# A change to a kernel

A Trainium2 kernel in raw Bass. Each change is traced through the code before it is run; then its result is given, and at the end why.

## The inputs

From the reference program:

~~~python
D_MODEL = 1024
BATCH = 1
SEQ = 256
DEPTH = 2
ATTN_GROUPS = ((128, 1), (512, 4), (2048, 16))
N_GROUPS = 3
ATTN_HEADS = 8
ATTN_HEAD_DIM = 128
ATTN_WIDTH = ATTN_HEADS * ATTN_HEAD_DIM
RET_HEADS = 4
RET_KEY_DIM = 256
RET_VAL_DIM = 512
RET_QK_WIDTH = RET_HEADS * RET_KEY_DIM
RET_V_WIDTH = RET_HEADS * RET_VAL_DIM
RET_CHUNK = 128
ROPE_BASE = 10000.0
D_FF = 2816
CONV_WIDTH = 3
PLE_DIM = 256
MAX_POS_OFFSET = 4096
IN_SIZES = (N_GROUPS * 3 * ATTN_WIDTH, RET_QK_WIDTH, RET_QK_WIDTH, RET_V_WIDTH, RET_V_WIDTH, D_MODEL, D_MODEL)
N_IN = sum(IN_SIZES)
DN_ALPHA = (2 * DEPTH) ** 0.25
DN_BETA = (8 * DEPTH) ** -0.25
LN_EPS = 1e-5
GN_EPS = 1e-6
kernel_name = 'hybrid_dilated_attn_retention_convffn_deepnorm'
_drawn_inputs = setup_inputs
def setup_inputs(seed: int = 0) -> dict:
    key = jax.random.key(seed)
    ks = jax.random.split(key, 20)
    f32 = jnp.float32
    def nrm(k, shape, scale):
        return jax.random.normal(k, shape, f32) * scale
    x = nrm(ks[0], (BATCH, SEQ, D_MODEL), 1.0)
    p = nrm(ks[1], (DEPTH, BATCH, SEQ, PLE_DIM), 1.0)
    offset = jax.random.randint(ks[2], (BATCH, 1), 0, MAX_POS_OFFSET, dtype=jnp.int32)
    positions = offset + jnp.arange(SEQ, dtype=jnp.int32)[None, :]
    w_in = nrm(ks[3], (DEPTH, D_MODEL, N_IN), D_MODEL ** -0.5)
    w_attn_proj = nrm(ks[4], (DEPTH, ATTN_WIDTH, D_MODEL), ATTN_WIDTH ** -0.5)
    w_ret_proj = nrm(ks[5], (DEPTH, RET_V_WIDTH, D_MODEL), RET_V_WIDTH ** -0.5)
    ret_gn_g = 1.0 + nrm(ks[6], (DEPTH, RET_V_WIDTH), 0.02)
    ret_gn_b = nrm(ks[7], (DEPTH, RET_V_WIDTH), 0.02)
    w_out = nrm(ks[8], (DEPTH, D_MODEL, D_MODEL), D_MODEL ** -0.5 * DN_BETA)
    ln1_g = 1.0 + nrm(ks[9], (DEPTH, D_MODEL), 0.02)
    ln1_b = nrm(ks[10], (DEPTH, D_MODEL), 0.02)
    w_up = nrm(ks[11], (DEPTH, D_MODEL, 2 * D_FF), D_MODEL ** -0.5)
    conv_w = nrm(ks[12], (DEPTH, CONV_WIDTH, 2 * D_FF), CONV_WIDTH ** -0.5)
    conv_b = nrm(ks[13], (DEPTH, 2 * D_FF), 0.02)
    w_down = nrm(ks[14], (DEPTH, D_FF, D_MODEL), D_FF ** -0.5 * DN_BETA)
    w_ple_gate = nrm(ks[15], (DEPTH, D_MODEL, D_MODEL), D_MODEL ** -0.5)
    w_ple_proj = nrm(ks[16], (DEPTH, PLE_DIM, D_MODEL), PLE_DIM ** -0.5 * DN_BETA)
    ln2_g = 1.0 + nrm(ks[17], (DEPTH, D_MODEL), 0.02)
    ln2_b = nrm(ks[18], (DEPTH, D_MODEL), 0.02)
    return {'x': x, 'p': p, 'positions': positions, 'w_in': w_in, 'w_attn_proj': w_attn_proj, 'w_ret_proj': w_ret_proj, 'ret_gn_g': ret_gn_g, 'ret_gn_b': ret_gn_b, 'w_out': w_out, 'ln1_g': ln1_g, 'ln1_b': ln1_b, 'w_up': w_up, 'conv_w': conv_w, 'conv_b': conv_b, 'w_down': w_down, 'w_ple_gate': w_ple_gate, 'w_ple_proj': w_ple_proj, 'ln2_g': ln2_g, 'ln2_b': ln2_b}
def setup_inputs(seed=0):
    import zlib
    import numpy as np
    out = dict(_drawn_inputs(seed))
    spreads = {}
    factors = {'ret_gn_g': 8.0, 'ret_gn_b': 8.0, 'conv_b': 6.12}
    for name, (base, spread) in spreads.items():
        noise = np.random.default_rng([zlib.crc32(name.encode()), seed]).standard_normal(out[name].shape)
        drawn = base * np.exp(spread * noise) if base else spread * noise
        out[name] = __import__('jax').numpy.asarray(drawn.astype(out[name].dtype))
    for name, factor in factors.items():
        out[name] = (out[name] * factor).astype(out[name].dtype)
    return out
~~~

## The kernel

This version passes the check below. Parts that the changes do not touch are left out, as marked.

~~~python
from contextlib import ExitStack
import concourse.bass as bass
import numpy as np
from concourse import mybir
F32 = mybir.dt.float32
F32R = mybir.dt.float32r
I32 = mybir.dt.int32
ACT = mybir.ActivationFunctionType
ALU = mybir.AluOpType
AX = mybir.AxisListType
P = 128
D = 1024
SEQ = 256
DEPTH = 2
TT = SEQ // P
KT = D // P
# ... lines 17 to 24 left out
LN_EPS = 1e-5
# ... lines 26 to 29 left out
CH = 256
CE = KT * CH
RING = 3
RQ0 = NG * 3 * D
RK0, RV0, RG0 = RQ0 + D, RQ0 + 2 * D, RQ0 + 4 * D
GA0, GR0 = RQ0 + 6 * D, RQ0 + 7 * D
NJ = 4
# ... lines 37 to 67 left out
def program(nc, x, xT, positions, w_in, w_attn_proj, w_ret_proj, w_out, w_up, w_down,
            w_ple_gate, ple_operands, ln_rows, feature_params, constants, out):
    prob_blocks = nc.dram_tensor("prob_blocks", (2, TT * 4, P, P), F32)
    ret_blocks = nc.dram_tensor("ret_blocks", (TT * 4, P, P), F32)
    ctx = ExitStack()
    with ctx:
        def sb(name, shape, dt=F32):
            return ctx.enter_context(nc.sbuf_tensor(name, shape, dt))
        def sem(name):
            return ctx.enter_context(nc.semaphore(name))
# ... lines 78 to 80 left out
        X = sb("X", [P, TT, D])
        xT_both = sb("xT_both", [P, KT, 2, SEQ], F32R)
        attn = sb("attn", [P, HEADS, 2, SEQ], F32R)
        ret = sb("ret", [P, 16, 2, SEQ], F32R)
        mid_hi = sb("mid_hi", [P, 3, 2, SEQ], F32R)
        mid_lo = sb("mid_lo", [P, 3, 2, SEQ], F32R)
# ... lines 87 to 90 left out
        stat = sb("stat", [P, 96])
# ... lines 92 to 100 left out
        xT_hi, xT_lo = xT_both[:, :, 0, :], xT_both[:, :, 1, :]
# ... lines 102 to 105 left out
        rv_hi = mid_hi[:, 0:2, :, :].rearrange("p s k t -> p (s k t)").rearrange("p (t n) -> p t n", t=TT)
        rv_lo = mid_lo[:, 0:2, :, :].rearrange("p s k t -> p (s k t)").rearrange("p (t n) -> p t n", t=TT)
        zero_r = mid_hi[:, 2, :, :].rearrange("p k t -> p (k t)")
        decayed_hi = mid_hi[:, 2, :, :].rearrange("p k t -> p (k t)")[:, 0:384]
        decayed_lo = mid_lo[:, 2, :, :].rearrange("p k t -> p (k t)")[:, 0:384]
        probT = view(0, (2, TT, 512))
        prob_flat = [view(a * TT * 512, (TT * 512,)) for a in range(2)]
# ... lines 113 to 131 left out
        ln_gb = view(0, (2, D))
        Y = view(2048, (TT, D))
        ple = view(4096, (TT, D))
# ... lines 135 to 144 left out
        mask = const[:, CC_MASK:CC_DEC].rearrange("p (t k) -> p t k", t=TT)
        decay = const[:, CC_DEC:CC_ID].rearrange("p (h k) -> p h k", h=RH)
        ident = const[:, CC_ID:CC_ID + P]
        st_gn = stat[:, 0:12]
        mv_gn = stat[:, 12:16].rearrange("p (t s) -> p t s", t=TT)
        ve_gn = stat[:, 16:18]
        rs_gn = stat[:, 18:20]
        st_ln = stat[:, 20:44].rearrange("p (t s) -> p t s", t=TT)
        mv_ln = stat[:, 44:48].rearrange("p (t s) -> p t s", t=TT)
        ve_ln = stat[:, 48:50]
        rs_ln = stat[:, 50:52]
        neg_max = [stat[:, 52 + 26 * a:54 + 26 * a] for a in range(2)]
        row_sum = [stat[:, 54 + 26 * a:56 + 26 * a] for a in range(2)]
        row_inv = [stat[:, 56 + 26 * a:58 + 26 * a] for a in range(2)]
        row_max = [stat[:, 58 + 26 * a:60 + 26 * a] for a in range(2)]
        half_neg = stat[:, 60:62]
        pair = [ctx.enter_context(nc.psum_tensor(f"bank{i}", [P, 2, 512], F32)) for i in range(2)]
        bank = [pair[i // 2][:, i % 2, :] for i in range(4)]
        acc = [ctx.enter_context(nc.psum_tensor(f"acc{i}", [P, 512], F32)) for i in range(4)]
# ... lines 164 to 183 left out
        prob_written = [sem(f"prob_written{a}") for a in range(2)]
        probT_in = [sem(f"probT_in{a}") for a in range(2)]
# ... lines 186 to 198 left out
        acc_part_done = sem("acc_part_done")
        ln_sum, ln_stats, ln_mean_var, ln_var_eps, ln_rstd, ln_by_g = (sem(n) for n in (
            "ln_sum", "ln_stats", "ln_mean_var", "ln_var_eps", "ln_rstd", "ln_by_g"))
# ... lines 202 to 211 left out
        def pair_of(c):
            return c % 2 if c < 11 else c - 13
# ... lines 214 to 216 left out
        def slot(l, c):
# ... lines 218 to 221 left out
        def _(sp):
            def load(l, g, c, src, width=CE):
                s = slot(l, c)
# ... lines 225 to 227 left out
                sp.wait_ge(lo_ready, g + c + 1)
                sp.dma_start(dst, src).then_inc(raw_loaded[s], 16)
# ... lines 230 to 232 left out
            def rows(l, r):
                sp.dma_start(ln_gb, ln_rows[l:l + 1, 2 * r * D:2 * (r + 1) * D].rearrange("l n -> (l n)")
                             .partition_broadcast(P).rearrange("p (r n) -> p r n", r=2)).then_inc(rows_in, 16)
            def x_tile(t):
                sp.dma_start(X[:, t, :], x[t * P:(t + 1) * P, :]).then_inc(x_in[t], 16)
            def blocks_out(dst, src, written):
                sp.dma_start(dst.rearrange("b p k -> p b k"), src.rearrange("p (b k) -> p b k", k=P)).then_inc(written, 16)
            def blocks_in(dst, src, landed):
                for n in range(4):
                    v = slice(n * 32, (n + 1) * 32)
                    sp.dma_start(dst[v, :].rearrange("p (b r) -> p b r", r=32),
                                 src[:, :, v].rearrange("b (i p) r -> p (b i) r", p=32)).then_inc(landed, 16)
            def prob_out(a, it):
                sp.wait_ge(prob_turned, 2 * it + a + 1)
                blocks_out(prob_blocks[a, :, :, :], prob_flat[a], prob_written[a])
            def prob_in(a, it):
                sp.wait_ge(prob_written[a], 16 * (it + 1))
                blocks_in(prob_flat[a], prob_blocks[a, :, :, :], probT_in[a])
            def ret_out(it):
                sp.wait_ge(ret_turned, it + 1)
                blocks_out(ret_blocks[:, :, :], ret_t_flat, ret_written)
            def ret_in(it):
                sp.wait_ge(ret_written, 16 * (it + 1))
                blocks_in(ret_y_flat, ret_blocks[:, :, :], ret_yT_in)
            def turned_blocks(it, c):
                if c == 1:
                    prob_out(0, it)
                    prob_out(1, it)
                if c == 2:
                    prob_in(0, it)
                    prob_in(1, it)
                if c == 4:
                    ret_out(it)
                    ret_in(it)
            def mixer_loads(l, j, c_from):
                rv, v0, v12, g01 = VALUES
                cols = [None] * C_MIX
                for u in range(2):
                    cols[rv + u] = j * RV + RV0 + u * CH
                    cols[v12 + u] = j * CH + (3 * (u + 1 if slot(l, v12) < RING - 1 else 2 - u) + 2) * D
                    cols[g01[u]] = j * RV + RG0 + u * CH
                cols[v0] = j * CH + 2 * D
                for i in range(6):
                    cols[3 + i] = j * CH + (3 * (i // 2) + i % 2) * D
                cols[9] = j * CH + RQ0
                cols[10] = j * CH + RK0
                for c in range(c_from, C_MIX):
                    load(l, l * C_LAYER + j * C_MIX, c, part(w_in, l, 0, KT, cols[c], CH))
                    if not l and not j and c == 7:
                        sp.dma_start(const[:, 0:CC_ID], constants[:, 0:CC_ID]).then_inc(const_in, 16)
                        for i in range(DEPTH):
                            sp.dma_start(feat[:, i, :], feature_params[i, :, :]).then_inc(feat_in, 16)
                    if j:
                        turned_blocks(l * NJ + j - 1, c)
            for q in range(4):
                sp.dma_start(raw[:, 0, q * CE // 4:(q + 1) * CE // 4].rearrange("p (k n) -> p k n", k=2),
                             part(w_in, 0, 2 * q, 2, 2 * D, CH)).then_inc(first_loaded[q] if q < 3 else raw_loaded[0], 16)
            sp.dma_start(xT_raw[:, 6:KT, :], xT[6 * P:KT * P, :].rearrange("(k p) t -> p k t", p=P)).then_inc(xT_in[3], 16)
            for l in range(DEPTH):
                L0 = l * C_LAYER
                if l == 0:
                    sp.dma_start(raw[:, 1, 0:CE // 2].rearrange("p (k n) -> p k n", k=4),
                                 part(w_in, 0, 0, 4, RV0, CH)).then_inc(first_loaded[3], 16)
                    sp.dma_start(raw[:, 1, CE // 2:CE].rearrange("p (k n) -> p k n", k=4),
                                 part(w_in, 0, 4, 4, RV0, CH)).then_inc(raw_loaded[1], 16)
                    sp.dma_start(raw[:, 2, 0:CE // 2].rearrange("p (k n) -> p k n", k=4),
                                 part(w_in, 0, 0, 4, RV0 + CH, CH)).then_inc(first_loaded[4], 16)
                    sp.dma_start(raw[:, 2, CE // 2:CE].rearrange("p (k n) -> p k n", k=4),
                                 part(w_in, 0, 4, 4, RV0 + CH, CH)).then_inc(raw_loaded[2], 16)
                    load(l, 0, 3, part(w_in, 0, 0, KT, 0, CH))
                    sp.dma_start(const[:, CC_ID:NCC], constants[:, CC_ID:NCC]).then_inc(ident_in, 16)
                    sp.dma_start(sinT[:, :].bitcast(I32), positions.rearrange("a t -> (a t)").partition_broadcast(P))\
                      .then_inc(angle_in, 16)
                    load(l, 0, 4, part(w_in, 0, 0, KT, D, CH))
# ... lines 307 to 322 left out
                for j in range(NJ - 2):
                    g = L0 + C_MERGE + j * 6
                    load(l, g, 5, part(w_in, l, 0, KT, j * CH + GA0 + CH, CH))
                    load(l, g, 6, part(w_out, l, j * 2, 2, 0, D))
# ... lines 327 to 333 left out
                sp.wait_ge(ret_lo_ready, (l + 1) * NJ)
                sp.wait_ge(attn_lo_ready, (l + 1) * 2 * NJ + 2)
                rows(l, 0)
# ... lines 337 to 339 left out
                load(l, g, C_PLE - 2, part(w_out, l, 2 * NJ - 4, 2, 0, D))
                load(l, g, C_PLE - 1, part(w_out, l, 2 * NJ - 2, 2, 0, D))
# ... lines 342 to 345 left out
                sp.wait_ge(chunk_done, L0 + C_PLE + RING)
                sp.dma_start(last_raw.rearrange("p (k n) -> p k n", k=2), part(w_down, l, 2 * NF - 2, 2, 0, D))\
# ... lines 348 to 350 left out
                with sp.Fori(0, NF - 3) as i:
                    g = sp.snap(L0 + C_MLP + i * 3)
                    load(l, g, 2, part(w_up, l, 0, KT, i * CH + CH, CH))
                    load(l, g, 3, part(w_up, l, 0, KT, i * CH + D_FF + CH, CH))
                    load(l, g, 4, part(w_down, l, i * 2, 2, 0, D))
                g = L0
                sp.wait_ge(x_rows, 4 * (2 * l + 1))
                rows(l, 1)
# ... lines 359 to 361 left out
                for i in range(2):
                    load(l, g, TAIL + 4 + i, part(w_down, l, 2 * (NF - 3 + i), 2, 0, D))
            for t in range(TT):
                for h in range(2):
                    v = slice(h * 512, (h + 1) * 512)
                    sp.wait_ge(x_rows, 4 * (2 * DEPTH - 1) + 2 * t + h + 1)
                    sp.dma_start(out[t * P:(t + 1) * P, v], X[:, t, v]).then_inc(stored, 16)
            sp.wait_ge(stored, 16 * 2 * TT)
        @block.scalar
        def _(act):
            def value(e):
                return e if isinstance(e, int) else act.snap(e)
            def to_hi(l, g, r, c):
                s = slot(l, c)
# ... lines 376 to 384 left out
            def x_high(m, t):
                for h in range(2):
                    act.wait_ge(lnT_done, (m - 1) * 4 + 2 * t + h + 1)
                    nc.scalar.activation(xT_hi[:, 4 * h:4 * h + 4, t * P:(t + 1) * P],
                                         acc[2 * t + h][:, :].rearrange("p (k t) -> p k t", k=4),
# ... lines 390 to 393 left out
                for k in range(4):
                    ins = nc.scalar.activation(ret_t[:, k, :].rearrange("p (t q) -> p t q", t=TT), ret_yT[:, :, k, :],
                                               ACT.Identity, scale=feat[:, l, j * 4 + PC_GG + k:j * 4 + PC_GG + k + 1],
                                               bias=feat[:, l, j * 4 + PC_GB + k:j * 4 + PC_GB + k + 1])
                ins.then_inc(ret_affine, 1)
            def ret_high(j, done):
                act.wait_ge(ret_gated, done)
                nc.scalar.activation(ret_hi[:, j * 4:j * 4 + 4, :], ret_t, ACT.Copy).then_inc(ret_hi_ready, 1)
            def finish_attn(j, done):
                for a in range(2):
                    act.wait_ge(pv_done, done * 2 - 1 + a)
                    nc.scalar.activation(attn_hi[:, j * 2 + a, :].rearrange("p (m r) -> p r m", r=2),
                                         acc[a][:, 0:SEQ].rearrange("p (r m) -> p r m", r=2),
                                         ACT.Copy).then_inc(attn_hi_ready, 1)
            def mid_high(n, slot=0):
                act.wait_ge(mid_ready, n)
                nc.scalar.activation(mid_hi[:, slot, :, :], mid, ACT.Copy).then_inc(mid_hi_ready, 1)
# ... lines 411 to 413 left out
            def mixer(l, j):
# ... lines 415 to 430 left out
                def near_high(i):
                    b = 2 * pair_of(3 + i)
                    act.wait_ge(bank_read[b], l * USES[b] + j * len(BANK_READERS[b]) + reads_before(b, 4 + i) + 1)
                    nc.scalar.activation(near_hi[:, i, :, :], qk[:, i, :, :], ACT.Copy).then_inc(near_hi_ready, 1)
                for c in range(C_MIX):
# ... lines 436 to 446 left out
                    if c in (rv, rv + 1):
# ... lines 448 to 453 left out
                        else:
                            if t == 0:
                                act.wait_ge(tile_done, tiles + 1)
                            else:
                                act.wait_ge(chunk_done, g + c + 1 + RING)
                            nc.scalar.activation(rv_hi[:, t, :], bank[bank_of(c)][:, :], ACT.Copy).then_inc(rv_hi_ready, 1)
                    if j and c == 0:
                        gates_silu(l, j)
                    if c == v0:
                        copy_out(g, c, bank_of(c), att_v0[:, it % 2, :, :])
                    if c in PAIRED:
                        if c < 9:
                            dst = qk[:, c - 3, :, :]
                        elif c < 11:
                            dst = roped[:, c - 9, :, :]
                        else:
                            dst = silu[:, 2 * (c - 13):2 * (c - 13) + 2, :]
                        act.wait_ge(chunk_done, g + c + 1 + RING)
                        nc.scalar.activation(dst, pair[pair_of(c)][:, :, SEQ:2 * SEQ], ACT.Copy,
# ... lines 473 to 492 left out
            def quarter_to_hi(c, q):
# ... lines 494 to 497 left out
                v = slice(q * CE // 4, (q + 1) * CE // 4)
# ... lines 499 to 507 left out
            for l in range(DEPTH):
# ... lines 509 to 523 left out
                    nc.scalar.activation(prod_sum[:, u, :, :], pair[u][:, :, SEQ:2 * SEQ], ACT.Copy).then_inc(merge_low, 1)
                nm = l * (NJ + NF)
                c0 = C_MERGE
                for c in range(5):
                    if c == 2:
                        finish_attn(NJ - 1, (l + 1) * NJ)
                    to_hi(l, L0, R0, c0 + c + 2)
                    if c == 0:
                        gates_silu(l, NJ)
                        gate_low(c0, 0, 0)
                    if c == 1:
                        gate_sigmoid(0, 0)
                        gate_low(c0 + 1, 0, 1)
                        ret_by_group(l, NJ - 1, (l + 1) * NJ)
                        ret_high(NJ - 1, (l + 1) * NJ)
                    if c == 2:
                        act.wait_ge(ret_lo_ready, (l + 1) * NJ)
                        gate_sigmoid(0, 1)
# ... lines 542 to 575 left out
                mid_high(nm + NJ, slot=1)
# ... lines 577 to 641 left out
                def steady(g, r, i, first=False):
                    n = value(nm + i + 1)
                    if not first:
# ... lines 645 to 653 left out
                steady(L0 + C_MLP, R0 + 16 * C_MLP // RING, 0, first=True)
# ... lines 655 to 669 left out
                mid_high(n + 1, slot=1)
# ... lines 671 to 677 left out
                mid_high(n + 2, slot=2)
# ... lines 679 to 686 left out
        def _(dve):
            def value(e):
                return e if isinstance(e, int) else dve.snap(e)
            def to_lo(l, g, c):
                dve.wait_ge(hi_ready, g + c + 1)
                s = slot(l, c)
                nc.vector.tensor_tensor(w_lo[:, s, :], raw[:, s, :], w_hi[:, s, :].bitcast(F32),
                                        ALU.subtract).then_inc(lo_ready, 1)
            def pieces_to_lo(l, g, c):
                dve.wait_ge(hi_ready, g + c + 1)
                s = slot(l, c)
                for q in range(4):
                    v = slice(q * CE // 4, (q + 1) * CE // 4)
                    nc.vector.tensor_tensor(w_lo[:, s, v], raw[:, s, v], w_hi[:, s, v].bitcast(F32),
                                            ALU.subtract).then_inc(piece_lo_ready if q < 3 else lo_ready, 1)
            def count_side_lo(ready, n):
                dve.wait_ge(ready, n)
                nc.vector.memset(stat[:, 76:77], 0.0).then_inc(lo_ready, 1)
            def mid_low(n, slot):
                dve.wait_ge(mid_hi_ready, n)
                nc.vector.tensor_tensor(mid_lo[:, slot, :, :], mid, mid_hi[:, slot, :, :].bitcast(F32),
                                        ALU.subtract).then_inc(mid_lo_ready, 1)
            def summed(n, q):
                t, h = q // 2, q % 2
                v = (slice(None), t, slice(h * 512, (h + 1) * 512))
                if q == 3 and n % 2 == 0:
                    dve.wait_ge(chunk_done, n // 2 * C_LAYER + C_PLE + RING)
                else:
                    dve.wait_ge(acc_part_done, 7 * (n // 2) + 3 * (n % 2) + q + 1)
                if n % 2:
                    nc.vector.tensor_tensor(Y[v], X[v], acc[q][:, :], ALU.add).then_inc(ln_sum, 1)
                else:
                    nc.vector.scalar_tensor_tensor(out=Y[v], in0=X[v], scalar=ALPHA, in1=acc[q][:, :],
                                                   op0=ALU.mult, op1=ALU.add).then_inc(ln_sum, 1)
                dve.wait_ge(ln_sum, n * 4 + q + 1)
                ins = nc.vector.bn_stats(st_ln[:, t, h * 6:(h + 1) * 6], Y[v])
                if h:
                    ins.then_inc(ln_stats, 1)
            def mean_and_variance(n, t):
                dve.wait_ge(ln_stats, n * TT + t + 1)
                nc.vector.bn_aggr(mv_ln[:, t, :], st_ln[:, t, :]).then_inc(ln_mean_var, 1)
                dve.wait_ge(ln_mean_var, n * TT + t + 1)
                nc.vector.tensor_scalar(ve_ln[:, t:t + 1], mv_ln[:, t, 1:2], LN_EPS, None, ALU.add)\
                  .then_inc(ln_var_eps, 1)
            def rows(n, t):
                dve.wait_ge(rows_in, 16 * (n + 1))
                for h in range(2):
                    v = (slice(None), t, slice(h * 512, (h + 1) * 512))
                    nc.vector.scalar_tensor_tensor(out=Y[v], in0=Y[v], scalar=mv_ln[:, t, 0:1],
                                                   in1=ln_gb[:, 0, h * 512:(h + 1) * 512],
                                                   op0=ALU.subtract, op1=ALU.mult).then_inc(ln_by_g, 1)
                dve.wait_ge(ln_rstd, n * TT + t + 1)
                for h in range(2):
                    v = (slice(None), t, slice(h * 512, (h + 1) * 512))
                    dve.wait_ge(ln_by_g, n * 4 + 2 * t + h + 1)
                    nc.vector.scalar_tensor_tensor(out=X[v], in0=Y[v], scalar=rs_ln[:, t:t + 1],
                                                   in1=ln_gb[:, 1, h * 512:(h + 1) * 512],
                                                   op0=ALU.mult, op1=ALU.add).then_inc(x_rows, 1)
            def x_low(m, t):
                for h in range(2):
                    dve.wait_ge(xT_hi_ready, m * 4 + 2 * t + h + 1)
                    v = (slice(None), slice(4 * h, 4 * h + 4), slice(t * P, (t + 1) * P))
                    nc.vector.tensor_tensor(xT_lo[v], acc[2 * t + h][:, :].rearrange("p (k t) -> p k t", k=4),
                                            xT_hi[v].bitcast(F32), ALU.subtract).then_inc(xT_lo_ready, 1)
            nc.vector.memset(zero_r.bitcast(F32), 0.0).then_inc(zeros_set, 1)
            nc.vector.memset(stat[:, 64:65], 0.0).then_inc(lo_ready, RING)
            nc.vector.memset(stat[:, 65:66], 0.0).then_inc(chunk_done, RING)
            for b in range(4):
                nc.vector.memset(stat[:, 66 + b:67 + b], 0.0).then_inc(bank_read[b], 1)
            nc.vector.memset(stat[:, 70:71], 0.0).then_inc(attn_lo_ready, 2)
            nc.vector.memset(stat[:, 71:72], 0.0).then_inc(ret_affine, 1)
            nc.vector.memset(stat[:, 72:73], 0.0).then_inc(ret_hi_ready, 1)
# ... lines 759 to 764 left out
            def angle_turns():
# ... lines 766 to 769 left out
                angle(nc.vector.tensor_scalar(turns, ang, 1.0 / TWO_PI, ROUND, ALU.mult, ALU.add))
                angle(nc.vector.tensor_scalar(turns, turns, ROUND, None, ALU.subtract))
            def angle_remainders():
                for part_of_2pi in (C1, C2, C3):
                    angle(nc.vector.scalar_tensor_tensor(out=ang, in0=turns, scalar=-part_of_2pi, in1=ang,
                                                         op0=ALU.mult, op1=ALU.add))
# ... lines 776 to 778 left out
                angle(nc.vector.tensor_scalar(cosT[:, :], turns, -1.0, TWO_PI / 4, ALU.mult, ALU.add))
            def quarter_to_lo(c, q):
# ... lines 781 to 784 left out
                v = slice(q * CE // 4, (q + 1) * CE // 4)
                nc.vector.tensor_tensor(w_lo[:, c, v], raw[:, c, v], w_hi[:, c, v].bitcast(F32),
                                        ALU.subtract).then_inc(first_lo if q < 3 else lo_ready, 1)
            for q in range(4):
                quarter_to_lo(0, q)
                dve.wait_ge(xT_hi_ready, q + 1)
                v = (slice(None), slice(2 * q, 2 * q + 2))
# ... lines 792 to 804 left out
            def finish_attn(j, done):
                for a in range(2):
                    dve.wait_ge(attn_hi_ready, done * 2 - 1 + a)
                    nc.vector.tensor_tensor(attn_lo[:, j * 2 + a, :].rearrange("p (m r) -> p r m", r=2),
                                            acc[a][:, 0:SEQ].rearrange("p (r m) -> p r m", r=2),
# ... lines 810 to 815 left out
            def mixer(l, j):
# ... lines 817 to 821 left out
                def high_part(c, dst, scale):
                    b = 2 * pair_of(c)
                    dve.wait_ge(mix_low, it * len(PAIRED) + PAIRED.index(c) + 1)
                    nc.vector.scalar_tensor_tensor(out=dst, in0=pair[pair_of(c)][:, :, 0:SEQ], scalar=scale, in1=dst,
                                                   op0=ALU.mult, op1=ALU.add).then_inc(bank_read[b], 1)
# ... lines 827 to 830 left out
                def rotate(i):
                    b = 2 * pair_of(9 + i)
# ... lines 833 to 845 left out
                    nc.vector.tensor_tensor(roped[:, i, 1, :], rope_s[:, 0, :], rope_c[:, 1, :], ALU.add)\
# ... lines 847 to 849 left out
                def mask_scores(a):
# ... lines 851 to 855 left out
                    for t in range(TT):
                        ins = nc.vector.tensor_tensor(prob[a][:, t, :], acc[2 * a + t][:, :], mask[:, t, :], ALU.add)
                    ins.then_inc(scores_masked, 1)
                def scores_max(a):
                    dve.wait_ge(scores_masked, it2 + a + 1)
                    nc.vector.reduce_max(row_max[a], prob[a], AX.X).then_inc(row_max_ready, 1)
# ... lines 862 to 871 left out
                def turn_prob(a):
                    dve.wait_ge(prob_ready, it2 + a + 1)
                    nc.vector.transpose(prob_flat[a], prob[a].rearrange("p t k -> p (t k)")).then_inc(prob_turned, 1)
# ... lines 875 to 882 left out
                def group_stats():
# ... lines 884 to 893 left out
                    nc.vector.tensor_scalar(ve_gn, mv_gn[:, :, 1], GN_EPS, None, ALU.add).then_inc(gn_var_eps, 1)
# ... lines 895 to 949 left out
            for l in range(DEPTH):
# ... lines 951 to 965 left out
                def merge(j, nm, slot=0):
# ... lines 967 to 977 left out
                    nc.vector.tensor_tensor(mid, prod_r.rearrange("p (a b) -> p a b", a=2),
                                            prod_a.rearrange("p (a b) -> p a b", a=2), ALU.add).then_inc(mid_ready, 1)
# ... lines 980 to 1015 left out
                merge(j, nm + NJ, slot=1)
# ... lines 1017 to 1020 left out
                summed(n2, 0)
                summed(n2, 1)
                mean_and_variance(n2, 0)
                rows(n2, 0)
                to_lo(l, L0, C_PLE + 1)
                summed(n2, 2)
                x_low(n2 + 1, 0)
                summed(n2, 3)
                mean_and_variance(n2, 1)
                rows(n2, 1)
# ... lines 1031 to 1035 left out
                for j in range(NJ):
# ... lines 1037 to 1041 left out
                    part = (slice(None), slice(None), slice(j * CH, (j + 1) * CH))
                    by = ple_sig.rearrange("p (t n) -> p t n", t=TT)
                    if j >= 2:
                        part, by = (slice(None), j - 2, slice(2 * CH, 4 * CH)), ple_sig
                    v, x = ple[part], X[part]
                    nc.vector.tensor_tensor(v, v, by, ALU.mult).then_inc(ple_ready, 1)
                    dve.wait_ge(ple_ready, l * NJ + j + 1)
                    nc.vector.scalar_tensor_tensor(out=x, in0=x, scalar=ALPHA, in1=v,
                                                   op0=ALU.mult, op1=ALU.add).then_inc(residual_ready, 1)
# ... lines 1051 to 1055 left out
                def up_sum(half, i):
                    dve.wait_ge(up_low, value(2 * i + (l * (2 * NF - 1) + half + 1)))
                    v = hpad[:, 2 * half:2 * half + 2, 2:2 + SEQ]
                    nc.vector.tensor_tensor(v, pair[half][:, :, 0:SEQ], v, ALU.add).then_inc(bank_read[2 * half], 1)
                def taps(half, i, whole=False):
# ... lines 1061 to 1065 left out
                    for tap in (1, 0):
                        for b in range(2):
                            blk = half * (NB // 2) + b
                            ins = nc.vector.scalar_tensor_tensor(
                                out=conv[:, 2 * half + b, :], in0=hpad[:, 2 * half + b, tap:tap + SEQ],
                                scalar=feat[:, l, bass.ds(i * 2 + (PC_CW + tap * NB + blk), 1)],
                                in1=conv[:, 2 * half + b, :], op0=ALU.mult, op1=ALU.add)
# ... lines 1073 to 1089 left out
                def steady(g, i, first=False):
                    gated(value(l * NF + i))
                    if not first:
# ... lines 1093 to 1100 left out
                steady(L0 + C_MLP, 0, first=True)
# ... lines 1102 to 1125 left out
                if l < DEPTH - 1:
                    g = L0 + C_LAYER
                    to_lo(l + 1, g, 0)
                    summed(n, 0)
                    summed(n, 1)
                    mean_and_variance(n, 0)
                    rows(n, 0)
                    to_lo(l + 1, g, 1)
                    x_low(n + 1, 0)
                    summed(n, 2)
                    summed(n, 3)
                    mean_and_variance(n, 1)
                    rows(n, 1)
                    count_side_lo(next_lo_ready, l + 1)
                    x_low(n + 1, 1)
                else:
                    for t in range(TT):
                        summed(n, 2 * t)
                        summed(n, 2 * t + 1)
                        mean_and_variance(n, t)
                        rows(n, t)
        @block.gpsimd
        def _(pool):
            nc.gpsimd.memset(half_neg, -0.5).then_inc(exponent_set, 1)
            pool.wait_ge(exponent_set, 1)
            def to_side_lo(l, g, c):
                pool.wait_ge(hi_ready, g + c + 1)
                s = slot(l, c)
                for q in range(4):
                    v = slice(q * CE // 4, (q + 1) * CE // 4)
                    nc.gpsimd.tensor_tensor(w_lo[:, s, v], raw[:, s, v], w_hi[:, s, v].bitcast(F32),
                                            ALU.subtract).then_inc(side_lo_ready, 1)
            def to_next_lo(l, g, c):
                pool.wait_ge(hi_ready, g + c + 1)
                s = slot(l, c)
                nc.gpsimd.tensor_tensor(w_lo[:, s, :], raw[:, s, :], w_hi[:, s, :].bitcast(F32),
                                        ALU.subtract).then_inc(next_lo_ready, 1)
            def rstd(n, t):
                pool.wait_ge(ln_var_eps, n * TT + t + 1)
                nc.gpsimd.tensor_tensor(rs_ln[:, t:t + 1], ve_ln[:, t:t + 1], half_neg[:, 0:1], ALU.pow)\
# ... lines 1166 to 1194 left out
        def _(pe):
# ... lines 1196 to 1198 left out
            def split_product(dst, st_hi, st_lo, mv_hi, mv_lo, start, stop):
                mm(dst, st_hi, mv_hi, start=start, stop=False)
                mm(dst, st_hi, mv_lo, start=False, stop=False)
                return mm(dst, st_lo, mv_hi, start=False, stop=stop)
# ... lines 1203 to 1206 left out
            def both_parts(l, g, c, p, src, k0=0, first=True, last=True, ks=range(KT), low_first=False, more=False):
                hi, lo = w_hi[:, slot(l, c), :], w_lo[:, slot(l, c), :]
                if low_first:
                    weights_ready(g, c)
                    for m in range(2):
                        for k in range(KT):
                            o = k * CH + m * P
                            mm(pair[p][:, m, SEQ:2 * SEQ], lo[:, o:o + P], src[:, k0 + k, 0, :],
                               start=first and k == 0, stop=k == KT - 1)
                    for m in range(2):
                        for k in range(KT):
                            o = k * CH + m * P
                            ins = mm(pair[p][:, m, :], hi[:, o:o + P], src[:, k0 + k, :, :].rearrange("p a t -> p (a t)"),
                                     start=False, stop=False, skip_group_check=True)
                    ins.then_inc(chunk_done, 1)
                    return
                if ks[0] == 0:
                    high_weights_ready(g, c)
                for m in range(2):
                    for k in ks:
                        o = k * CH + m * P
                        mm(pair[p][:, m, :], hi[:, o:o + P], src[:, k0 + k, :, :].rearrange("p a t -> p (a t)"),
                           start=first and k == 0, stop=False, skip_group_check=more)
                if ks[0] == 0:
                    weights_ready(g, c)
                for m in range(2):
                    for k in ks:
                        o = k * CH + m * P
                        ins = mm(pair[p][:, m, SEQ:2 * SEQ], lo[:, o:o + P], src[:, k0 + k, 0, :],
                                 start=False, stop=last and k == KT - 1, skip_group_check=more)
                if ks[-1] == KT - 1:
                    ins.then_inc(chunk_done, 1)
            def one_part(l, g, c, p, src):
                weights_ready(g, c)
                hi, lo = w_hi[:, slot(l, c), :], w_lo[:, slot(l, c), :]
                for m in range(2):
                    for k in range(KT):
                        o = k * CH + m * P
                        ins = split_product(pair[p][:, m, 0:SEQ], hi[:, o:o + P], lo[:, o:o + P],
                                            src[:, k, 0, :], src[:, k, 1, :], k == 0, k == KT - 1)
                ins.then_inc(chunk_done, 1)
            def token_half(l, c, b, t, ks=range(KT), joint=False):
                hi, lo = w_hi[:, slot(l, c), :], w_lo[:, slot(l, c), :]
                for k in ks:
                    ins = split_product(bank[b][:, t * CH:(t + 1) * CH],
                                        xT_hi[:, k, t * P:(t + 1) * P], xT_lo[:, k, t * P:(t + 1) * P],
                                        hi[:, k * CH:(k + 1) * CH], lo[:, k * CH:(k + 1) * CH],
# ... lines 1254 to 1256 left out
            def high_parts_first(c, q, b, tiles):
                ks = (2 * q, 2 * q + 1)
                each = [(t, k) for t in tiles for k in ks]
                hi, lo = w_hi[:, c, :], w_lo[:, c, :]
# ... lines 1261 to 1267 left out
                for i, (t, k) in enumerate(each):
                    product(t, k, xT_hi, hi, q == 0 and i == 0, False)
                x_low_first = c > 0
                for low in (x_low_first, not x_low_first):
# ... lines 1272 to 1278 left out
                    for i, (t, k) in enumerate(each):
                        ins = product(t, k, xT_lo if low else xT_hi, hi if low else lo, False, end and i == len(each) - 1)
                if q == 3 and tiles[-1] == TT - 1:
                    ins.then_inc(chunk_done, 1)
            def two_chunks(l, c, b, t, ks=range(KT), every_second=False, j=NJ):
                def tokens(x, k):
                    if every_second and x is xT_hi and j < 3:
                        return even_odd_hi[:, k, t * P:(t + 1) * P]
                    if every_second and x is xT_lo and j < 2:
                        return even_odd_lo[:, k, t * P:(t + 1) * P]
                    return x[:, k, t:SEQ:2] if every_second else x[:, k, t * P:(t + 1) * P]
                both = slice(slot(l, c), slot(l, c) + 2) if slot(l, c) < RING - 1 else slice(0, RING, RING - 1)
                for k in ks:
                    ins = split_product(bank[b][:, :].rearrange("p (u n) -> p u n", u=2),
# ... lines 1293 to 1300 left out
                weights_ready(g, c)
                for t in range(TT):
                    token_half(l, c, b, t)
            def x_tile_ready(m, t):
                pe.wait_ge(xT_lo_ready, m * 4 + 2 * t + 2)
            def keep_clock(n):
                for _ in range(n):
                    mm(bank[0][:, :], zero_r[:, 0:P], zero_r, start=True, stop=True)
            def mid_tile(hi, lo, t, slot, part=None, parts=2, first=False):
                for h in range(2):
                    for k in range(2):
                        o = k * D + h * 512
                        ins = split_product(acc[2 * t + h][:, :],
                                            mid_hi[:, slot, k, t * P:(t + 1) * P],
                                            mid_lo[:, slot, k, t * P:(t + 1) * P],
                                            hi[:, o:o + 512], lo[:, o:o + 512],
                                            first and k == 0, part is not None and k == 1)
                    if part is not None and h < parts:
                        ins.then_inc(part, 1)
                return ins
            def from_mid(l, g, c, n, first=False):
                pe.wait_ge(mid_lo_ready, n)
                weights_ready(g, c)
                hi, lo = w_hi[:, slot(l, c), :], w_lo[:, slot(l, c), :]
                mid_tile(hi, lo, 0, 0, first=first)
                mid_tile(hi, lo, 1, 0, first=first).then_inc(chunk_done, 1)
            def transpose_half(m, t, h):
                for k in range(4 * h, 4 * h + 4):
                    ins = nc.tensor.transpose(acc[2 * t + h][:, (k % 4) * P:(k % 4 + 1) * P],
                                              X[:, t, k * P:(k + 1) * P], ident)
# ... lines 1331 to 1335 left out
            def attend(done):
                for a in range(2):
                    pe.wait_ge(probT_in[a], 64 * done)
                    d = slice(a * P, (a + 1) * P)
                    by_query = acc[a][:, 0:SEQ].rearrange("p (t q) -> p t q", t=TT)
                    for t in range(TT):
                        q = slice(t * P // TT, P)
                        mm(by_query[:, :, q], att_v0[:, (done - 1) % 2, t, d],
                           probT[:, a, :, t * P + t * P // TT:(t + 1) * P], start=(t == 0), stop=False)
                    for t in range(TT):
                        for i in range(2):
                            ins = mm(acc[a][:, t * P:(t + 1) * P], att_v12[:, i, t, d],
                                     probT[:, a, t, (2 + i) * P:(3 + i) * P], start=False, stop=(t == 1 and i == 1))
                    ins.then_inc(pv_done, 1)
            def mixer(l, j):
# ... lines 1351 to 1355 left out
                def bank_free(c):
                    b = 2 * pair_of(c) if c in PAIRED else bank_of(c)
                    pe.wait_ge(bank_read[b], used[b] + reads_before(b, c) + 1)
                    if c in (3, 4, 14):
                        other = 2 * pair_of(c) + 1
                        pe.wait_ge(bank_read[other], used[other] + reads_before(other, c) + 1)
                def scores(a):
                    for t in range(TT):
                        split_product(acc[2 * a + t][:, 0:SEQ], near_hi[:, 0, a, t:SEQ:2], near_lo[:, 0, a, t:SEQ:2],
                                      near_hi[:, 1, a, :], near_lo[:, 1, a, :], True, True)
                        for i in range(1, NG):
                            ins = mm(acc[2 * a + t][:, (i + 1) * P:(i + 2) * P], qk[:, 2 * i, a, t:SEQ:2],
                                     qk[:, 2 * i + 1, a, t:SEQ:2], start=True, stop=True)
                    ins.then_inc(scores_done, 1)
                def behind(c):
# ... lines 1371 to 1380 left out
                    if c == 12:
                        pe.wait_ge(roped_ready, it2 + 2)
                        pe.wait_ge(scores_masked, it2 + 2)
                        for h in range(2):
                            mm(acc[3][:, 0:SEQ], roped[:, 1, h, 0:P], roped[:, 0, h, :], start=(h == 0), stop=(h == 1))
                        for h in range(2):
                            ins = mm(acc[3][:, SEQ:384], roped[:, 1, h, P:SEQ], roped[:, 0, h, P:SEQ],
                                     start=(h == 0), stop=(h == 1))
                        ins.then_inc(ret_scores_done, 1)
                    if c == 13:
# ... lines 1391 to 1393 left out
                        for o, (dst, t) in enumerate(((acc[2], 0), (acc[3], 0), (acc[3], 1))):
                            v = slice(o * P, (o + 1) * P)
                            ins = split_product(dst[:, :], decayed_hi[:, v], decayed_lo[:, v],
# ... lines 1397 to 1425 left out
                for c in range(begin, C_MIX):
# ... lines 1427 to 1433 left out
                            pe.wait_ge(even_odd_ready, 2 * l + 2)
                        two_chunks(l, c, bank_of(c), 0, every_second=c == v12, j=j)
                        bank_free(c + 1)
                        two_chunks(l, c, bank_of(c + 1), 1, every_second=c == v12, j=j)
                    elif c == v0:
                        by_token(l, g, c, bank_of(c))
                        behind(c)
                    elif c in PAIRED:
                        both_parts(l, g, c, pair_of(c), xT_both, low_first=c in (6, 8, 10))
                        behind(c)
            pe.wait_ge(zeros_set, 1)
            pe.wait_ge(bank_read[0], 1)
            keep_clock(9)
            for l in range(DEPTH):
                L0 = l * C_LAYER
                mixer(l, 0)
                for j in range(1, NJ):
# ... lines 1451 to 1453 left out
                def gate(c, u, j, low_first=False):
                    pair_free(u, U_MERGE[2 * u] + 2 * j)
                    both_parts(l, L0, c, u, xT_both, low_first=low_first)
                def last_mids(mids, n, between=None):
                    for t in range(TT):
                        for i, (c, slot_of_mid) in enumerate(mids):
                            if t and i == len(mids) - 1 and between is not None:
                                transpose_x(between, 0)
                            if t == 0:
                                pe.wait_ge(mid_lo_ready, n + i + 1)
                                if c is None:
                                    pe.wait_ge(last_lo_ready, l + 1)
                                else:
                                    weights_ready(L0, c)
                            if c is None:
                                hi, lo = last_hi, last_lo
                            else:
                                hi, lo = w_hi[:, slot(l, c), :], w_lo[:, slot(l, c), :]
                            if i < len(mids) - 1:
                                ins = mid_tile(hi, lo, t, slot_of_mid)
                            else:
                                ins = mid_tile(hi, lo, t, slot_of_mid, acc_part_done, 1 if t and c is not None else 2)
                            if t and c is not None:
                                ins.then_inc(chunk_done, 1)
                def attended(c, j, low_first=False):
                    pair_free(1, U_MERGE[2] + 2 * j + 1)
                    both_parts(l, L0, c, 1, attn, low_first=low_first)
                g = C_MERGE
                nm = l * (NJ + NF)
                pe.wait_ge(bank_read[1], l * USES[1] + U_MERGE[1] + 1)
                gate(g, 0, 0)
                gate(g + 1, 1, 0, low_first=True)
                pair_free(0, U_MERGE[0] + 1)
                both_parts(l, L0, g + 2, 0, ret, 0, last=False)
                attend((l + 1) * NJ)
                both_parts(l, L0, g + 3, 0, ret, KT, first=False, ks=range(KT // 2))
                pe.wait_ge(ret_lo_ready, (l + 1) * NJ)
                both_parts(l, L0, g + 3, 0, ret, KT, first=False, ks=range(KT // 2, KT))
                pe.wait_ge(attn_lo_ready, (l + 1) * 2 * NJ + 2)
                attended(g + 4, 0, low_first=True)
                for j in range(1, NJ):
                    g = C_MERGE + (j - 1) * 6
                    gate(g + 5, 0, j)
                    if j < NJ - 1:
                        from_mid(l, L0, g + 6, nm + j, first=j == 1)
# ... lines 1499 to 1501 left out
                    both_parts(l, L0, g + 7, 0, ret, 0, last=False, low_first=True)
                    both_parts(l, L0, g + 8, 0, ret, KT, first=False, more=True)
                    if j < NJ - 1:
                        attended(g + 9, j, low_first=True)
# ... lines 1506 to 1509 left out
                for u in range(2):
                    weights_ready(L0, C_PLE + u)
                    s = slot(l, C_PLE + u)
                    hi, lo = w_hi[:, s, :], w_lo[:, s, :]
                    for t in range(TT):
                        b = 2 * u + t
                        pe.wait_ge(bank_read[b], l * USES[b] + (U_PLE[b] + 1))
                        for k in range(2):
                            o = 1024 + k * SEQ + t * P
                            ins = split_product(bank[b][:, :], hi[:, o:o + P], lo[:, o:o + P],
                                                hi[:, k * 512:(k + 1) * 512], lo[:, k * 512:(k + 1) * 512],
# ... lines 1521 to 1548 left out
                def up(g, c, half, i):
                    pe.wait_ge(bank_read[2 * half], l * USES[2 * half] + i + (U_MLP[2 * half] + 1))
                    both_parts(l, g, c, half, xT_both, low_first=half == 1)
# ... lines 1552 to 1559 left out
                from_mid(l, g, 4, nm + 1, first=True)
# ... lines 1561 to 1570 left out
                one_part(l, L0, TAIL + 3, 1, xT_both)
                last_mids(((TAIL + 4, 0), (TAIL + 5, 1), (None, 2)), nm + NF - 3,
                          between=2 * l + 1 if l < DEPTH - 1 else None)
# ... lines 1574 to 1594 left out
def kernel(**inputs):
# ... lines 1596 to 1605 left out
    arrays = {
        "x": a["x"].reshape(SEQ, D), "xT": a["x"].reshape(SEQ, D).T, "positions": a["positions"],
# ... lines 1608 to 1620 left out
~~~

## The check

Each version is built for the chip and then run in the instruction-level simulator with its race detector on. The run must end, and the outputs must be finite and agree with the reference within bounds. A version can fail by a data race, a semaphore race, a deadlock, NaN or inf, wrong values, a read of memory that it has not written, or a refusal by the build. The simulator fills memory that was never written with NaN and refuses most reads of bytes that still belong to an earlier tile.

## Change 1, to the kernel above

~~~diff
--- before.py
+++ after.py
@@ -150,6 +150,7 @@
         ve_gn = stat[:, 16:18]
         rs_gn = stat[:, 18:20]
         st_ln = stat[:, 20:44].rearrange("p (t s) -> p t s", t=TT)
+        st_last = stat[:, 0:24]
         mv_ln = stat[:, 44:48].rearrange("p (t s) -> p t s", t=TT)
         ve_ln = stat[:, 48:50]
         rs_ln = stat[:, 50:52]
@@ -722,6 +723,19 @@
                 ins = nc.vector.bn_stats(st_ln[:, t, h * 6:(h + 1) * 6], Y[v])
                 if h:
                     ins.then_inc(ln_stats, 1)
+            def last_tile_sums(n):
+                for q in range(4):
+                    h, v = q // 2, slice(q * CH, (q + 1) * CH)
+                    dve.wait_ge(acc_part_done, 7 * (n // 2) + 3 * (n % 2) + 3 + max(q - 1, 0))
+                    nc.vector.tensor_tensor(Y[:, 1, v], X[:, 1, v], acc[2 + h][:, q % 2 * CH:(q % 2 + 1) * CH], ALU.add)\
+                      .then_inc(ln_sum, 1)
+                    dve.wait_ge(ln_sum, n * 4 + 2 + q + 1)
+                    ins = nc.vector.bn_stats(st_last[:, 6 * q:6 * q + 6], Y[:, 1, v])
+                ins.then_inc(ln_stats, 1)
+                dve.wait_ge(ln_stats, n * TT + 2)
+                nc.vector.bn_aggr(mv_ln[:, 1, :], st_last).then_inc(ln_mean_var, 1)
+                dve.wait_ge(ln_mean_var, n * TT + 2)
+                nc.vector.tensor_scalar(ve_ln[:, 1:2], mv_ln[:, 1, 1:2], LN_EPS, None, ALU.add).then_inc(ln_var_eps, 1)
             def mean_and_variance(n, t):
                 dve.wait_ge(ln_stats, n * TT + t + 1)
                 nc.vector.bn_aggr(mv_ln[:, t, :], st_ln[:, t, :]).then_inc(ln_mean_var, 1)
@@ -1139,11 +1153,12 @@
                     count_side_lo(next_lo_ready, l + 1)
                     x_low(n + 1, 1)
                 else:
-                    for t in range(TT):
-                        summed(n, 2 * t)
-                        summed(n, 2 * t + 1)
-                        mean_and_variance(n, t)
-                        rows(n, t)
+                    summed(n, 0)
+                    summed(n, 1)
+                    mean_and_variance(n, 0)
+                    rows(n, 0)
+                    last_tile_sums(n)
+                    rows(n, 1)
         @block.gpsimd
         def _(pool):
             nc.gpsimd.memset(half_neg, -0.5).then_inc(exponent_set, 1)
@@ -1306,8 +1321,19 @@
             def keep_clock(n):
                 for _ in range(n):
                     mm(bank[0][:, :], zero_r[:, 0:P], zero_r, start=True, stop=True)
-            def mid_tile(hi, lo, t, slot, part=None, parts=2, first=False):
+            def mid_tile(hi, lo, t, slot, part=None, parts=2, first=False, fine=False):
                 for h in range(2):
+                    if fine and h:
+                        for v in range(2):
+                            n = slice(v * CH, (v + 1) * CH)
+                            for k in range(2):
+                                o = k * D + 512 + v * CH
+                                ins = split_product(acc[2 * t + 1][:, n],
+                                                    mid_hi[:, slot, k, t * P:(t + 1) * P],
+                                                    mid_lo[:, slot, k, t * P:(t + 1) * P],
+                                                    hi[:, o:o + CH], lo[:, o:o + CH], False, v == 1 and k == 1)
+                            ins.then_inc(part, 1)
+                        return ins
                     for k in range(2):
                         o = k * D + h * 512
                         ins = split_product(acc[2 * t + h][:, :],
@@ -1439,7 +1465,7 @@
                         by_token(l, g, c, bank_of(c))
                         behind(c)
                     elif c in PAIRED:
-                        both_parts(l, g, c, pair_of(c), xT_both, low_first=c in (6, 8, 10))
+                        both_parts(l, g, c, pair_of(c), xT_both, low_first=c in (4, 6, 8, 10))
                         behind(c)
             pe.wait_ge(zeros_set, 1)
             pe.wait_ge(bank_read[0], 1)
@@ -1472,7 +1498,8 @@
                             if i < len(mids) - 1:
                                 ins = mid_tile(hi, lo, t, slot_of_mid)
                             else:
-                                ins = mid_tile(hi, lo, t, slot_of_mid, acc_part_done, 1 if t and c is not None else 2)
+                                ins = mid_tile(hi, lo, t, slot_of_mid, acc_part_done, 1 if t and c is not None else 2,
+                                               fine=t == 1 and c is None and between is None)
                             if t and c is not None:
                                 ins.then_inc(chunk_done, 1)
                 def attended(c, j, low_first=False):
~~~

### Trace

1. The hunks, in order.
- a. New view `st_last = stat[:, 0:24]`, SBUF.
- b. New VectorE function `last_tile_sums`: reads `X`, `acc[2]`, `acc[3]`; writes `Y`, `st_last`, `mv_ln`, `ve_ln`; uses `acc_part_done`, `ln_sum`, `ln_stats`, `ln_mean_var`, `ln_var_eps`.
- c. Last layer: `last_tile_sums(n)` replaces `summed(n, 2)`, `summed(n, 3)`, `mean_and_variance(n, 1)`.
- d. `mid_tile` gains `fine`: for `h = 1`, `acc[2*t+1]` is written in two 256-column halves, each incrementing `part`.
- e. `low_first` also for mixer chunk 4.
- f. `fine` is set when `t == 1`, `c is None`, `between is None`.

2. Count of `acc_part_done`. The wait in `summed` is `7*(n//2) + 3*(n%2) + q + 1`. The first norm of a layer gets 3 increments (t=0: 2, t=1: 1, then `chunk_done`), the second gets 4 (`c is None`, parts 2). The line setting `n` is left out; the store wait `4*(2*DEPTH-1) + 2*t + h + 1` against `x_rows` (4 per norm) makes the last norm n = 3. Base 7 + 3 = 10. `fine` holds only for l = 1, in the call with `(None, 2)`. Increments there: 11 (`acc[0]`), 12 (`acc[1]`), 13 (`acc[2]`, h=0, ordinary path), 14 (`acc[3][:, 0:256]`), 15 (`acc[3][:, 256:512]`). The extra increment comes last in the program, so earlier counts stay as they were.

3. Waits in `last_tile_sums`, value `13 + max(q-1, 0)`:
- q=0: 13, reads `acc[2][:, 0:256]`
- q=1: 13, reads `acc[2][:, 256:512]`
- q=2: 14, reads `acc[3][:, 0:256]`
- q=3: 15, reads `acc[3][:, 256:512]`

Each read waits for the matmul that finishes its own columns, and the increments sit on the matmuls. The columns of `Y` and `X`, `q*256`, match `h*512 + (q%2)*256`. The data dependencies are met.

4. Is the q=2 read alone in its bank? `acc[3]` is `[P, 512]` fp32, 2048 bytes a partition: one bank. After increment 14 TensorE goes on to v=1: k = 0, 1, three `mm` each, six matmuls into `acc[3][:, 256:512]` on all 128 partitions. The branch holds no `pe.wait_ge` between v=0 and v=1. VectorE at q=2 needs only 14 and then reads `acc[3][:, 0:256]` on all 128 partitions. Nothing puts that read after increment 15, and nothing puts the six matmuls after the read: TensorE does not wait on `ln_sum` in the printed branch. The Trainium skill, "PSUM — Partial Sum Buffer", states that two engines on one bank and quadrant at once collide even on disjoint columns, and that guards must go by bank, not by address. All four quadrants are shared here. In the earlier version `summed(3, 3)` waited for 14, the last write to that bank. The new pair is unordered on every schedule: a PSUM bank conflict. Whether the two overlap in time depends on how far VectorE lags behind through `rows(n, 0)`, but no semaphore forbids it. The accumulation group is also still open after increment 14, since `stop` is `v == 1 and k == 1`; the same page says that the hardware allows a synchronised read of a partial sum in mid-group.

5. `acc[2]` at q=0, 1: increment 13 is on the last matmul into that bank, and the later matmuls go to `acc[3]`, a separate tensor of a full bank. No shared bank there.

6. Accumulation in the `fine` branch. `start` is False throughout, as in the ordinary path with `first=False`; the group was opened by `from_mid(l, g, 4, nm + 1, first=True)` over all 512 columns, so the bits are set and both halves add. Weight columns: `o = k*D + 512 + v*CH` gives 512, 768, 1536, 1792, which tile the earlier 512..1023 and 1536..2047. Output 256 columns, legal. The sums are unchanged. `return ins` is followed by `if t and c is not None`, false here.

7. `ln_sum`. Before: 12 after three norms, 14 after `summed(3, 0)` and `summed(3, 1)`. New increments 15..18; waits `12 + 2 + q + 1` = 15, 16, 17, 18. Each `bn_stats` waits for its own add. `ln_stats`: `summed(3, 1)` brings 7, the last `bn_stats` brings 8, wait `3*2 + 2` = 8. `ln_mean_var` wait 8, met by the new `bn_aggr`. `ln_var_eps` reaches 8, which `rstd(3, 1)` waits for (`n*TT + t + 1`). All counts agree.

8. `st_last` overlap. Columns 0:24 cover `st_gn` 0:12, `mv_gn` 12:16, `ve_gn` 16:18, `rs_gn` 18:20, and 20:24, the first four columns of `st_ln[:, 0, :]` (20:32). All 24 are written by the four `bn_stats` (0:6, 6:12, 12:18, 18:24) before `bn_aggr` reads them, behind the `ln_stats` wait of 8 on the last of the four. Columns 20:24 were read by `bn_aggr` of tile 0; `dve.wait_ge(ln_mean_var, 7)` in `mean_and_variance(3, 0)` orders that read before the q=3 write. The group-norm users of 0:20 are mostly left out; the printed one is in the mixer, which precedes the merge and MLP. Four equal groups of 256 give the mean and variance of 1024 elements. `mv_ln[:, 1, :]` is 46:48, outside the view.

9. Removed waits. `summed(3, 2)` and `summed(3, 3)` carried `acc_part_done` 13, 14 and `ln_sum` 15, 16; `mean_and_variance(3, 1)` carried the two waits of 8. All have counterparts in step 3 and step 7, except that the whole-bank guard on `acc[3]` is gone for q=2. `rows(3, 1)` reads `mv_ln[:, 1, 0:1]` after the `ln_mean_var` wait, and `Y[:, 1]` after `ln_sum` 18. `x_rows` still ends at 16.

10. Hunk e. For c = 4, `pair_of(4)` = 0, slot and `bank_free(c)` waits unchanged; its call site is left out. The `low_first` path calls `weights_ready(g, c)` first, then for each m starts a group on columns 256:512 of bank m with the low weights, clearing that bank's bits. The high products then run on 0:512 with `start=False`: columns 0:256 overwrite at k=0 and add afterwards, columns 256:512 add. The result is hi·hi in 0:256 and lo·hi + hi·lo in 256:512, equal to the other path. One `chunk_done` increment on the last matmul, as before. Could the earlier wait for the low weights deadlock? The body of `weights_ready` and VectorE's order of `to_lo` are left out. On TensorE the wait moves ahead only of matmuls that increment nothing, so no increment is delayed behind a new dependency, and no cycle is added.

11. Weighing. Steps 2, 3, 5 to 10 close: counts match, values are preserved, no new cycle appears. Step 4 stays open: VectorE's read of `acc[3][:, 0:256]` after `acc_part_done` 14 and TensorE's six writes to `acc[3][:, 256:512]` share a bank with no ordering. The uncertainty is whether the detector judges by bank or by bytes; by bytes the version would run clean. The check lists a PSUM bank conflict among data races, so the forecast is a failure of that kind near the end of the last layer.

Verdict before the run: it fails with a data race (chance of passing: 20 in 100).

### Result

The version failed with a data race.

~~~text
PsumBankConflict: PSUM bank conflict (core 0): DVE READ(acc3) and the earlier PE WRITE(acc3) both use PSUM bank 7, partitions 0-31, and nothing orders them: the earlier instruction is PE instruction #7991 and engine DVE is only synchronized with PE instructions through #7985.
Prior Instruction I-12218 :  PE Matmult out=[dt.float32@acc3_set+256:[[512, 128], [1, 256]]] in=[dt.float32r@ret_set+1792:[[8192, 128], [1, 256]], dt.float32r@mid_lo_set+1408:[[1536, 128], [1, 128]]] start_tensor_calc=False stop_tensor_calc=True tile_size=(128, 128) tile_position=(0, 0)  update:S[acc_part_done]++1
Current Instruction I-4475 : DVE TensorTensor wait:S[acc_part_done]>=14 out=[dt.float32@scratch_set+3584:[[13056, 128], [1, 256]]] in=[dt.float32@X_set+1536:[[2048, 128], [1, 256]], dt.float32@acc3_set:[[512, 128], [1, 256]]] op=AluOpType.add  update:S[ln_sum]++1
~~~

## Why change 1 failed

Another version passed the same check. Against the failing version (the hunks that bear on the fault; 7 others are left out):

~~~diff
--- before.py
+++ after.py
@@ -723,19 +726,6 @@
                 ins = nc.vector.bn_stats(st_ln[:, t, h * 6:(h + 1) * 6], Y[v])
                 if h:
                     ins.then_inc(ln_stats, 1)
-            def last_tile_sums(n):
-                for q in range(4):
-                    h, v = q // 2, slice(q * CH, (q + 1) * CH)
-                    dve.wait_ge(acc_part_done, 7 * (n // 2) + 3 * (n % 2) + 3 + max(q - 1, 0))
-                    nc.vector.tensor_tensor(Y[:, 1, v], X[:, 1, v], acc[2 + h][:, q % 2 * CH:(q % 2 + 1) * CH], ALU.add)\
-                      .then_inc(ln_sum, 1)
-                    dve.wait_ge(ln_sum, n * 4 + 2 + q + 1)
-                    ins = nc.vector.bn_stats(st_last[:, 6 * q:6 * q + 6], Y[:, 1, v])
-                ins.then_inc(ln_stats, 1)
-                dve.wait_ge(ln_stats, n * TT + 2)
-                nc.vector.bn_aggr(mv_ln[:, 1, :], st_last).then_inc(ln_mean_var, 1)
-                dve.wait_ge(ln_mean_var, n * TT + 2)
-                nc.vector.tensor_scalar(ve_ln[:, 1:2], mv_ln[:, 1, 1:2], LN_EPS, None, ALU.add).then_inc(ln_var_eps, 1)
             def mean_and_variance(n, t):
                 dve.wait_ge(ln_stats, n * TT + t + 1)
                 nc.vector.bn_aggr(mv_ln[:, t, :], st_ln[:, t, :]).then_inc(ln_mean_var, 1)
@@ -1153,12 +1143,11 @@
                     count_side_lo(next_lo_ready, l + 1)
                     x_low(n + 1, 1)
                 else:
-                    summed(n, 0)
-                    summed(n, 1)
-                    mean_and_variance(n, 0)
-                    rows(n, 0)
-                    last_tile_sums(n)
-                    rows(n, 1)
+                    for t in range(TT):
+                        summed(n, 2 * t)
+                        summed(n, 2 * t + 1)
+                        mean_and_variance(n, t)
+                        rows(n, t)
         @block.gpsimd
         def _(pool):
             nc.gpsimd.memset(half_neg, -0.5).then_inc(exponent_set, 1)
@@ -1321,19 +1310,8 @@
             def keep_clock(n):
                 for _ in range(n):
                     mm(bank[0][:, :], zero_r[:, 0:P], zero_r, start=True, stop=True)
-            def mid_tile(hi, lo, t, slot, part=None, parts=2, first=False, fine=False):
+            def mid_tile(hi, lo, t, slot, part=None, parts=2, first=False):
                 for h in range(2):
-                    if fine and h:
-                        for v in range(2):
-                            n = slice(v * CH, (v + 1) * CH)
-                            for k in range(2):
-                                o = k * D + 512 + v * CH
-                                ins = split_product(acc[2 * t + 1][:, n],
-                                                    mid_hi[:, slot, k, t * P:(t + 1) * P],
-                                                    mid_lo[:, slot, k, t * P:(t + 1) * P],
-                                                    hi[:, o:o + CH], lo[:, o:o + CH], False, v == 1 and k == 1)
-                            ins.then_inc(part, 1)
-                        return ins
                     for k in range(2):
                         o = k * D + h * 512
                         ins = split_product(acc[2 * t + h][:, :],
@@ -1498,8 +1476,7 @@
                             if i < len(mids) - 1:
                                 ins = mid_tile(hi, lo, t, slot_of_mid)
                             else:
-                                ins = mid_tile(hi, lo, t, slot_of_mid, acc_part_done, 1 if t and c is not None else 2,
-                                               fine=t == 1 and c is None and between is None)
+                                ins = mid_tile(hi, lo, t, slot_of_mid, acc_part_done, 1 if t and c is not None else 2)
                             if t and c is not None:
                                 ins.then_inc(chunk_done, 1)
                 def attended(c, j, low_first=False):
~~~

With `fine` set, `mid_tile` writes `acc[3]` in two 256-column halves and runs `ins.then_inc(part, 1)` after each, taking `acc_part_done` to 14, then 15. In `last_tile_sums`, q=2 waits for 7 + 3 + 3 + 1 = 14 and reads `acc[3][:, 0:256]`. That is I-4475: `X_set+1536` is tile 1, column 512.

The wait covers TensorE through #7985. The second half is six more matmuls (two k, three `mm` each), ending at #7991, I-12218: output offset 256, weight offset 1024 + 512 + 256 = 1792, `stop` set. `acc[3]` is 512 fp32 per partition, one bank, number 7, so the read and these writes share a bank unordered.

The deciding rule, from the Trainium skill, "PSUM — Partial Sum Buffer", and applied by the message: two engines on one bank and quadrant must be ordered even on disjoint columns.

The passing version drops the `fine` branch and `last_tile_sums`. `summed(n, 3)` also waits for 14, but there 14 sits on the last matmul into `acc[3]`, so the bank is quiet. That cures the fault by giving up the split.

A chip would be harmed whenever the two overlap in time: that page reports a collision error and mostly wrong read data (not run).

The trace in hindsight. Step 4 decided it: the read after 14 against six unordered matmuls in the same bank, matching #7985 to #7991. One sentence of step 11 is false: the check as printed names a data race but does not list a PSUM bank conflict under it; only the result shows the conflict counted that way. The result settles the doubt of step 11: the detector judges by bank, not by bytes. Step 2 inferred n = 3 and the count of 3 for first norms around left-out lines; the wait `>=14` agrees. Step 6 took the group's opening from `from_mid(..., first=True)` with neighbouring lines left out. Step 10 rested on the unprinted `weights_ready`; the run reached the last norm without deadlock. The `bn_aggr` over `st_last` and the output values of steps 6, 8 and 10 were not run to a comparison.

To carry over. When a change splits a PSUM accumulator by columns so that another engine can read the first part early, check whether the parts share a 2 KiB bank and quadrant; if they do, the two engines must be ordered on that bank: the reader's wait can cover the last matmul into that bank, not only into its own columns.
